# A change to a kernel

A Trainium2 kernel in raw Bass. Each change is traced through the code before it is run; then its result is given, and at the end why.

## The inputs

From the reference program:

~~~python
D_MODEL = 1024
BATCH = 1
SEQ = 512
DEPTH = 2
SSM_WIDTH = D_MODEL // 2
SSM_GROUP = 16
SSM_GROUPS = SSM_WIDTH // SSM_GROUP
SSM_STATE = 64
POOL_WIDTH = D_MODEL // 2
POOL_WINDOWS = (2, 4, 8, 16)
POOL_GROUP = POOL_WIDTH // len(POOL_WINDOWS)
HEAD_DIM = 64
N_HEADS = (D_MODEL // 2) // HEAD_DIM
N_KV_HEADS = 2
GQA_GROUP = N_HEADS // N_KV_HEADS
ATTN_WIDTH = N_HEADS * HEAD_DIM
KV_WIDTH = N_KV_HEADS * HEAD_DIM
BRANCH_WIDTH = D_MODEL // 2
N_BRANCH = 3
CMP_BLOCK = 32
CMP_STRIDE = 16
CMP_HIDDEN = 256
SEL_BLOCK = 64
SEL_TOP = 16
WINDOW = 512
Q_BLOCK = 64
ROPE_THETA = 10000.0
FF_HIDDEN = -(-8 * D_MODEL // (3 * 256)) * 256
DEEPNORM_ALPHA = (2 * DEPTH) ** 0.25
DEEPNORM_BETA = (8 * DEPTH) ** -0.25
LN_EPS = 1e-5
NEG = -1e30
IN_SIZES = (SSM_WIDTH, POOL_WIDTH, ATTN_WIDTH) + (KV_WIDTH,) * 6 + (3 * N_HEADS, N_BRANCH * D_MODEL)
IN_WIDTH = sum(IN_SIZES)
IN_OFFSETS = tuple(sum(IN_SIZES[:i + 1]) for i in range(len(IN_SIZES) - 1))
~~~

The reference program's inputs, by name, type and shape:

~~~text
x: float32 [1, 512, 1024]
positions: int32 [1, 512]
w_in: float32 [2, 1024, 5400]
ssm_a_re: float32 [2, 32, 64]
ssm_a_im: float32 [2, 32, 64]
ssm_log_dt: float32 [2, 32]
ssm_b_re: float32 [2, 32, 64, 16]
ssm_b_im: float32 [2, 32, 64, 16]
ssm_c_re: float32 [2, 32, 16, 64]
ssm_c_im: float32 [2, 32, 16, 64]
ssm_d: float32 [2, 512]
ssm_w_glu: float32 [2, 512, 1024]
pool_w: float32 [2, 4, 128, 128]
pool_scale: float32 [2, 512]
cmp_pos: float32 [2, 2, 32, 64]
cmp_w1: float32 [2, 2, 2048, 256]
cmp_b1: float32 [2, 2, 256]
cmp_w2: float32 [2, 2, 256, 64]
w_branch: float32 [2, 3, 512, 1024]
w_out: float32 [2, 1024, 1024]
ln_g: float32 [2, 2, 1024]
ln_b: float32 [2, 2, 1024]
ffn_w_in: float32 [2, 1024, 5632]
ffn_w_out: float32 [2, 2816, 1024]
~~~

## The kernel

This version passes the check below. Parts that the changes do not touch are left out, as marked.

~~~python
import math
from contextlib import ExitStack
import numpy as np
import concourse.bass as bass
from concourse import mybir
D, S, L, P = 1024, 512, 2, 128
KD = D // P
FF = 2816
KF = FF // P
HD, CH, NCMP, CSTR = 64, 256, 31, 16
NP = 32
SG, SC, SN = 32, 16, 64
TAP, NCH = 8, S // 8
GP = SG // 2
ALPHA = (2 * L) ** 0.25
# ... lines 16 to 24 left out
NA1, NA2, NB1, NB2, NGL, NC, NO, NF, NG = 6, 4, 2, 4, 4, 10, KD, 2 * KF, KF
# ... lines 26 to 31 left out
OC = OGL + NGL
OO = OC + 2 * NC
OF = OO + NO
OG = OF + NF
NSLAB = OG + NG
# ... lines 37 to 41 left out
for _n, _w in (("are", GP), ("aim", GP), ("ldt", GP), ("bre", GP * SC), ("bim", GP * SC), ("cre", GP * SC),
               ("cim", GP * SC), ("dsk", SG), ("psc", 4), ("b1", 4), ("wg", KD * 32), ("wpool", 4 * P),
# ... lines 44 to 53 left out
def build_program(nc, wstream, w1s, smalls, norms, consts, xin, pos, out):
# ... lines 55 to 59 left out
    ADD, SUB, MUL, MAX, MIN = ALU.add, ALU.subtract, ALU.mult, ALU.max, ALU.min
# ... lines 61 to 65 left out
    def place(name, at, shape, dt=f32):
        n = 1
        for d in shape[1:]:
            n *= d
        used[name] = (at, at + n)
        return nc.alloc_sbuf_tensor_at(name, shape, dt, offset=base + 4 * at)
# ... lines 72 to 80 left out
    xf_at = top[0]
    top[0] += KD * S
    xh = own("xh", [P, KD, S], f32r)
    xl = own("xl", [P, KD, S], f32r)
    raw = own("raw", [P, 2, 1024])
    whi = own("whi", [P, 2, 1024], f32r)
    wlo = own("wlo", [P, 2, 1024], f32r)
    big_at = top[0]
    top[0] += 2 * KF * S
# ... lines 90 to 95 stand in the diff
    nsl = place("nsl", big_at + 10240, [P, 4, S], f32r)
    plh = place("plh", xf_at, [P, 4, S], f32r)
    pll = place("pll", xf_at + 2048, [P, 4, S], f32r)
    glh = place("glh", big_at + 16384, [P, 4, S], f32r)
    gll = place("gll", big_at + 18432, [P, 4, S], f32r)
    upool = place("upool", big_at + 20480, [P, 4, S])
    ys_at = top[0]
    ysh = own("ysh", [P, 4, S], f32r)
    ysl = own("ysl", [P, 4, S], f32r)
    mgh = place("mgh", ys_at, [P, KD, S], f32r)
    mgl = place("mgl", big_at + 12288, [P, KD, S], f32r)
# ... lines 107 to 113 left out
    nrm = own("nrm", [P, L, 32])
# ... lines 115 to 122 left out
    pa = place("pa", big_at + 8192, [P, 10, S])
    at = big_at + 8192 + 10 * S
# ... lines 125 to 143 left out
    assert at <= big_at + 20480, at - big_at
    at = big_at + 4096
# ... lines 146 to 148 left out
    assert at <= big_at + 6144
    yfm = place("yfm", big_at + 6144, [P, 4, S])
    at = xf_at
# ... lines 152 to 156 left out
    at = big_at + 8192
# ... lines 158 to 160 left out
    assert at <= big_at + 8192 + 6 * S
    vmat_b = place("vmat_b", big_at + 2048, [P, 2, 4, TAP * SC])
    u8_d = place("u8_d", big_at + 8192 + 6 * S, [P, 8, NCH])
# ... lines 164 to 166 left out
    ksh_c = place("ksh_c", big_at + 20480, [P, S])
# ... lines 168 to 170 left out
    at = ys_at
# ... lines 172 to 176 left out
    hid = place("hid", big_at + 20480 + 1024, [P, 4, 2 * NP])
    hgt = place("hgt", big_at + 20480 + 1280, [P, 4, 2 * NP])
    hidt = place("hidt", big_at + 20480 + 1536, [P, CH])
    rt1 = place("rt1", big_at + 20480 + 512, [P, S])
    rt2 = place("rt2", big_at + 20480 + 1024, [P, S])
    at = big_at + 12288
# ... lines 183 to 188 left out
    qraw_a = place("qraw_a", big_at + 11776, [P, S])
    qsh_a = place("qsh_a", big_at + 3584, [P, S])
    pc_a = place("pc_a", big_at + 10880, [P, 4, 2, NP])
    qraws = (qraw_a, qraw_b)
    qhi = place("qhi", big_at + 19200, [P, S], f32r)
    qlo = place("qlo", big_at + 19712, [P, S], f32r)
# ... lines 195 to 200 left out
    assert at <= big_at + 20480
# ... lines 202 to 207 left out
    tg2 = place("tg2", big_at + 20480, [P, 2, S])
# ... lines 209 to 216 left out
    with ctx:
# ... lines 218 to 220 left out
        raw_loaded = [sem("raw_loaded_even"), sem("raw_loaded_odd")]
        hi_ready, lo_ready, slab_done = sem("hi_ready"), sem("lo_ready"), sem("slab_done")
# ... lines 223 to 226 left out
        w1_in = [sem("w1_keys_in"), sem("w1_values_in")]
# ... lines 228 to 257 left out
        t_psum, ln_var, ln_sd, ln_scalars, ln_first, ln_second, xt_psum, ln_x = (
            sem(n) for n in ("t_psum", "ln_var", "ln_sd", "ln_scalars", "ln_first", "ln_second", "xt_psum", "ln_x"))
# ... lines 260 to 263 left out
        def tile_bank(fh, t):
            return 4 + t if fh == 0 else t
# ... lines 266 to 312 left out
        def _(sp):
            sp.dma_start(raw[:, 0, :], wstream[0, :, :]).then_inc(raw_loaded[0], 16)
            sp.wait_ge(x_hi, 2)
            sp.dma_start(raw[:, 1, :], wstream[1, :, :]).then_inc(raw_loaded[1], 16)
            with sp.Fori(0, L * NSLAB // 2 - 1) as h:
                for s in range(2):
                    sp.wait_ge(lo_ready, h * 2 + (s + 3))
                    sp.dma_start(raw[:, s, :], wstream[ds(h * 2 + (s + 2), 1), :, :].rearrange("a p n -> p (a n)"))\
                        .then_inc(raw_loaded[s], 16)
            for half in range(2):
                for g in range(4):
                    if g % 2 == 0:
                        sp.wait_ge(ln_x, (2 * L - 1) * 8 + 2 * half + g // 2 + 1)
                    else:
                        sp.wait_ge(x_ready, 2 * L * 8 + 2 * half + g // 2 + 1)
                    part = slice(2 * half, 2 * half + 2), slice(2 * P * g, 2 * P * g + 2 * P)
                    sp.dma_start(out[:, part[0], part[1]], xt[:, part[0], part[1]]).then_inc(out_done, 16)
            sp.wait_ge(out_done, 128)
        @block.gpsimd
        def _(pool):
            def wait(signal, value):
                pool.drain()
                pool.wait_ge(signal, value)
                pool.tensor_tensor(carry[:, 0:1], carry[:, 1:2], carry[:, 1:2], ADD)
# ... lines 337 to 345 left out
            wait(x_in[3], 16)
# ... lines 347 to 354 left out
            def cmul(orr, oi, ar, ai, br, bi, t1, t2):
# ... lines 356 to 358 left out
                tt(orr, t1, t2, SUB)
                pool.drain()
                tt(t1, ar, bi, MUL)
                tt(t2, ai, br, MUL)
                pool.drain()
                return tt(oi, t1, t2, ADD)
            for l in range(L):
                if l:
                    wait(mix_ready, l * 4 + 1)
                    load_head(l)
                    load_small(l)
                def load_w1():
                    for j in range(2):
                        pool.dma_start(w1[:, j, :], w1s[ds(l * 2 + j, 1), :, :].rearrange("a p n -> p (a n)")).then_inc(w1_in[j], 16)
                if l:
                    wait(slab_done, l * NSLAB + 2)
                    load_w1()
                if l:
                    wait(ln_x, l * 16)
                    for t in range(4):
                        pool.dma_start(scr_x[:, t, :], xt[:, t, :]).then_inc(x_stored, 16)
                wait(sincos_ready, l + 1)
                pool.memset(php[:, 0, 0, :], 1.0)
                pool.memset(php[:, 1, 0, :], 0.0)
                pool.memset(eph[:, 0, :, 0:1], 1.0)
                pool.memset(eph[:, 1, :, 0:1], 0.0)
                for w in (1, 2, 4):
                    lo, n = slice(1, w + 1), slice(w + 1, 2 * w + 1)
                    pr, pi = bc(php[:, 0, w, :], 1, w), bc(php[:, 1, w, :], 1, w)
                    cmul(php[:, 0, n, :], php[:, 1, n, :], php[:, 0, lo, :], php[:, 1, lo, :], pr, pi, lam[:, 0, lo, :], lam[:, 1, lo, :])
                    pool.drain()
                tt(lam[:, 0, :, :], php[:, 0, :, :], rp[:, :, :], MUL)
                tt(lam[:, 1, :, :], php[:, 1, :, :], rp[:, :, :], MUL).then_inc(lam_ready, 1)
                if l == 0:
                    wait(slab_done, 4)
                    load_w1()
# ... lines 395 to 408 left out
                def shift_q(j):
                    slab = first_slab(j - 1)
                    wait(act_out_freed, l * ACT_OUTS + 2 + (slab + 1))
# ... lines 412 to 419 left out
                for t in range(4):
                    wait(slab_done, l * NSLAB + OC + 15 + t + 3)
                    pool.dma_start(xt[:, t, :], (scr_x if l else xin)[:, t, :]).then_inc(x_back, 16)
        @block.tensor
        def _(pe):
            def products(bank, slot, blocks, hi, lo, first=True, last=True):
                for i, (blk, k) in enumerate(blocks):
                    wh = whi[:, slot, blk * P:blk * P + P]
                    wl = wlo[:, slot, blk * P:blk * P + P]
                    pe.matmul(ps[:, bank, :], wh, hi[:, k, :], start=first and i == 0, stop=False)
                    pe.matmul(ps[:, bank, :], wh, lo[:, k, :], start=False, stop=False)
                    m = pe.matmul(ps[:, bank, :], wl, hi[:, k, :], start=False, stop=last and i == len(blocks) - 1)
                return m
            def x_slab(h, c, bank, freed, o):
                pe.wait_ge(lo_ready, h * 2 + (c + 3))
                pe.wait_ge(freed, o)
                products(bank, c % 2, [(k, k) for k in range(KD)], xh, xl).then_inc(slab_done, 1)
            def x_quarter(n, half, g, x_before):
                cols = slice(2 * P * half, 2 * P * half + 2 * P)
# ... lines 439 to 445 stand in the diff
                return m
            def residual(n, fh):
                if n % 2 == 0 and fh == 0:
                    pe.wait_ge(x_back, (n // 2 + 1) * 64)
                for t in range(4):
# ... lines 451 to 468 stand in the diff
                        for t in range(2):
                            x = pe.transpose(ps[:, turned_bank(half, g), 2 * P * m + P * t:2 * P * m + P * t + P],
                                             rt[:, 2 * half + t, 2 * P * g + P * m:2 * P * g + P * m + P], ident)
                    x.then_inc(xt_psum, 1)
            def to_tokens(n, at, pairs, hi, lo, freed, taken, each, rt):
                for fh in range(2):
                    if fh:
                        pe.wait_ge(dve_out_freed, freed)
                    residual(n, fh)
                    for s in range(pairs - 2 * fh):
                        c = at + fh * pairs + s
                        pe.wait_ge(lo_ready, c + 3)
# ... lines 481 to 521 stand in the diff
                wg = smv("wg", KD, 32)
                for k in range(KD):
                    m = pe.matmul(ps[32 * (k % 4):32 * (k % 4) + 32, 7, :].rearrange("p (t j) -> p t j", j=P), wg[:, k, :],
                                  xt[:, :, P * k:P * k + P], start=k < 4, stop=k >= 4)
                m.then_inc(qgate_psum, 1)
                pe.wait_ge(consts_in, 48)
                pe.wait_ge(act_out_freed, ao + 2 + 6)
                for v in range(2):
                    for t in range(4):
                        m = pe.transpose(ps[:, 2 + v, P * t:P * t + P], pa[:, 4 + v, P * t:P * t + P], ident)
# ... lines 532 to 712 left out
                def part_slab(n, k0, k1):
                    if k0 == 0:
                        pe.wait_ge(lo_ready, l * NSLAB + (n + 3))
                        pe.wait_ge(act_out_freed, ao + (n + 2))
                    m = products(6, n % 2, [(k, k) for k in range(k0, k1)], xh, xl, k0 == 0, k1 == KD)
                    if k1 == KD:
                        m.then_inc(slab_done, 1)
# ... lines 720 to 728 left out
                part_slab(OB1 + 11, 0, KD)
# ... lines 730 to 735 left out
                for i in range(32):
# ... lines 737 to 751 left out
                    if j < 3 or u < 6:
                        at, k0, k1 = unit_part(j, u)
                        part_slab(first_slab(j) + at, k0, k1)
# ... lines 755 to 766 left out
                with pe.Fori(0, NGL // 2) as i:
# ... lines 768 to 770 left out
                    for c in range(2):
                        pe.wait_ge(lo_ready, h * 2 + (c + 3))
                        pe.wait_ge(dve_out_freed, do + DGL + i * 4 + (2 * c + 2))
                        products(2 * c, c, four, ysh, ysl)
                        products(2 * c + 1, c, four_up, ysh, ysl).then_inc(slab_done, 1)
                pe.wait_ge(mix_ready, l * 4 + 5)
                pe.wait_ge(dve_out_freed, do + DC + 2)
                for c in range(2 * NC):
# ... lines 779 to 784 left out
                    pe.wait_ge(lo_ready, l * NSLAB + OC + c + 3)
# ... lines 786 to 791 left out
                    hi, lo = {0: (plh, pll), 1: (glh, gll), 4: (nsh, nsl)}[q]
                    products(bank, c % 2, four, hi, lo)
                    products(bank + 1, c % 2, four_up, hi, lo).then_inc(slab_done, 1)
                to_tokens(l * 2, l * NSLAB + OO, KD // 2, mgh, mgl, do + 4 + DF, mg_ready, lambda s: l * 4 + s + 1, xt)
                first_pair(l * 2 + 1, l * NSLAB + OF, xt)
                for c in (2, 3):
                    x_slab(hl_ + OF // 2, c, c, dve_out_freed, do + DF + (c + 1))
                with pe.Fori(0, NF // 4 - 1) as i:
                    for c in range(4):
                        h = hl_ + OF // 2 + 2 + i * 2
                        x_slab(h, c, c, dve_out_freed, do + DF + 4 + i * 4 + (c + 1))
                to_tokens(l * 2 + 1, l * NSLAB + OG, KF // 2, hh, hl, do + 4 + DVE_OUTS, ff_ready, lambda s: l * KF + 2 * s + 2, xt)
            turn_back(2 * L - 1, 1, xt)
        @block.scalar
        def _(act):
            def split_hi(h, c):
# ... lines 808 to 813 stand in the diff
                pair = slice(2 * half, 2 * half + 2)
                act.wait_ge(ln_var, n * 2 + half + 1)
                act.activation(lnrs[:, pair], lnrs[:, pair], ACT.Sqrt).then_inc(ln_sd, 1)
# ... lines 817 to 823 stand in the diff
            def gained(n, half, g, rt, last):
                if last and g % 2:
                    return
                act.wait_ge(xt_psum, n * 8 + 4 * half + g + 1)
                for m in range(2):
                    at = n % 2 * 16 + 2 * g + m
                    gain, shift = nrm[:, n // 2, at:at + 1], nrm[:, n // 2, at + 8:at + 9]
                    src = ps[:, turned_bank(half, g), 2 * P * m:2 * P * m + 2 * P].rearrange("p (t j) -> p t j", j=P)
                    x = act.activation(token_view(rt, half, g)[:, m, :, :], src, ACT.Identity, bias=shift, scale=gain)
                x.then_inc(ln_x, 1)
            def ln_part(n, next_slab, rt):
# ... lines 835 to 847 stand in the diff
            def x_part(buf, q):
                return buf[:, 2 * (q // 2):2 * (q // 2) + 2, 4 * P * (q % 2):4 * P * (q % 2) + 4 * P].rearrange("p t (m j) -> p m t j", j=P)
            def x_blocks(buf, q):
                return buf[:, 4 * (q % 2):4 * (q % 2) + 4, 2 * P * (q // 2):2 * P * (q // 2) + 2 * P].rearrange("p m (t j) -> p m t j", j=P)
            for q in range(4):
                part = slice(2 * (q // 2), 2 * (q // 2) + 2), slice(4 * P * (q % 2), 4 * P * (q % 2) + 4 * P)
                act.dma_start(xt[:, part[0], part[1]], xin[:, part[0], part[1]]).then_inc(x_in[q], 16)
            for q in range(4):
                act.wait_ge(x_in[q], 16)
                act.activation(x_blocks(xh, q), x_part(xt, q), ACT.Copy).then_inc(x_hi, 1)
                if q == 0:
                    split_hi(0, 0)
            split_hi(0, 1)
            for l in range(L):
                hl_ = l * (NSLAB // 2)
                ao = l * ACT_OUTS
                def a1_split(i):
                    split_hi(hl_ + i // 2, i % 2 + 1)
                def a1_out(i):
                    slab_out(hl_ + i // 2, i % 2)
                    act.activation(pa[:, i, :], ps[:, i % 2 if i > 1 else 4 + i, :], ACT.Copy).then_inc(act_out_freed, 1)
# ... lines 869 to 908 left out
                act.activation(gqt[:, :], ps[:, 7, :], ACT.Copy).then_inc(qgate_copied, 1)
                load_z2(0, 1)
                act.wait_ge(vtok_psum, l * 2 + 2)
                act.activation(vtok[:, :, :, :].rearrange("p v t d -> p (v t d)"), ps[:, 2:4, :].rearrange("p b n -> p (b n)"), ACT.Copy)\
                   .then_inc(vtok_ready, 1)
                def a2_split(i):
                    split_hi(hl_ + (OA2 + i - i % 2) // 2, i % 2 + 1)
                def a2_out(i):
                    slab_out(hl_ + (OA2 + i - i % 2) // 2, i % 2)
                    for t in range(TAP):
                        x = act.activation(pa[:, 6 + i, t * NCH:(t + 1) * NCH],
                                           ps[:, i % 2, :].rearrange("p (n t) -> p t n", t=TAP)[:, TAP - 1 - t, :], ACT.Copy)
# ... lines 921 to 929 left out
                def s5_turned(b):
                    act.wait_ge(vt_psum, b + 1)
                    act.activation(vt[:, :, :, :].rearrange("p q g n -> p (q g n)"), ps[:, 4:6, :].rearrange("p b n -> p (b n)"), ACT.Copy)\
                       .then_inc(vt_ready, 1)
                def s5_kernels(b):
                    act.wait_ge(ka_psum, b + 1)
                    for g in range(4):
                        x = act.activation(kam[:, 2 * g:2 * g + 2, :], ps[2 * SC * g:2 * SC * g + SC, 2:4, 0:P], ACT.Copy)
# ... lines 938 to 962 left out
                for j in range(2):
                    rows = slice(64 * j, 64 * j + 2 * NP)
                    x = act.activation(hidt[rows, :], ps[rows, 6, 0:CH], ACT.Copy)
                x.then_inc(hid_copied, 1)
                def s5_outputs(b, j):
# ... lines 968 to 970 left out
                    for par in range(2):
                        src = ps[:, 3 + 4 * par if j == 3 else 6 + par, 0:256]
                        x = act.activation(y8[:, :, :, :].rearrange("p t (g q) c -> p q g t c", q=2)[:, par, :, :, :],
                                           src.rearrange("p (g t c) -> p g t c", g=4, t=4), ACT.Copy)
                    x.then_inc(y8_ready, 1)
                def y_back(b, j, bank):
                    act.wait_ge(yt_psum, b + 1)
                    act.activation(yfm[:, j, :].rearrange("p (h t n) -> p h t n", h=2, t=4),
                                   ps[:, bank, :].rearrange("p (t h n) -> p h t n", h=2, t=4), ACT.Copy).then_inc(yfm_in, 1)
                def b1_split(i):
                    split_hi(hl_ + OB1 // 2, i)
                def u_out(i, n, bank):
                    slab_out(hl_, n)
                    act.activation(upool[:, i, :], ps[:, bank, :], ACT.Copy).then_inc(act_out_freed, 1)
# ... lines 985 to 987 left out
                def query_out(j, n, bank):
                    slab_out(hl_, n)
                    act.activation(att_bufs(j)[0][:, :], ps[:, bank, :], ACT.Copy, scale=SCALE).then_inc(act_out_freed, 1)
# ... lines 991 to 1050 left out
                def scale(i):
                    n = P * (i % 8 // 2 + 1)
                    act.wait_ge(s_ratio, l * 32 + (i + 1))
                    act.activation(prob[:, i % 3, 0, 0:n], prob[:, i % 3, 0, 0:n], ACT.Copy, scale=tiny[:, 52 + 2 * (i % 3):53 + 2 * (i % 3)])\
                       .then_inc(p_first, 1)
                def heads_out(j):
                    act.wait_ge(o_psum, l * 4 + (j + 1))
                    act.activation(nsh[:, j, :], ps[:, 7, :], ACT.Copy).then_inc(o_hi, 1)
# ... lines 1059 to 1063 left out
                def mix_hi(g):
                    act.wait_ge(mix_psum, l * 4 + (g + 1))
                    act.activation(plh[:, g, :], ps[:, mix_bank(g), :], ACT.Copy, scale=smv("psc")[:, g:g + 1]).then_inc(mix_hi_ready, 1)
                for i in range(32):
# ... lines 1068 to 1071 left out
                    if u < 4:
                        act.activation(probt[:, i % 2, :, 0:w], ps[:, 2, 0:2 * w].rearrange("p (v n) -> p v n", v=2), ACT.Copy).then_inc(pt_first, 1)
                    else:
                        act.activation(probt[:, i % 2, 0, 0:w], ps[:, 2, 0:w], ACT.Copy).then_inc(pt_first, 1)
# ... lines 1076 to 1083 left out
                    at, k0, k1 = unit_part(j, u)
                    n = first_slab(j) + at
                    if k0 == 0 and at < 3:
                        split_hi(hl_, n + 1)
# ... lines 1088 to 1096 left out
                    if u == 2:
                        act.wait_ge(cs_tpsum, b + 1)
                        act.activation(pct[:, :], ps[0:2 * NP, 3, :], ACT.Copy).then_inc(cs_tready, 1)
                        act.wait_ge(ygelu_ready, b + 1)
                        act.activation(ysh[:, j, :].rearrange("p (n t) -> p n t", t=TAP), ygt[:, :].rearrange("p (t n) -> p n t", n=NCH), ACT.Copy, scale=0.5)\
                           .then_inc(ys_hi, 1)
                    if j < 3 and at and k1 == KD:
# ... lines 1104 to 1110 left out
                with act.Fori(0, NGL // 2) as i:
                    h = hl_ + OGL // 2 + i
                    for c in range(2):
                        split_hi(h, c + 1)
# ... lines 1115 to 1117 left out
                        act.activation(glh[:, ds(i * 2 + c, 1), :].rearrange("p a n -> p (a n)"), gv[:, :], ACT.Copy, scale=0.5).then_inc(glu_hi, 1)
                def merged_hi(pr):
                    act.wait_ge(mg_raw, l * 4 + pr + 1)
                    act.activation(mgh[:, 2 * pr:2 * pr + 2, :], acc[:, :, :], ACT.Copy, scale=0.5 / ALPHA).then_inc(mg_hi, 1)
                for c in range(2 * NC):
                    split_hi(hl_ + OC // 2, c + 1)
                    if c % 5 == 3:
                        slab_out(hl_ + OC // 2, c)
                        act.activation(tg2[:, :, :].rearrange("p b n -> p (b n)"), ps[:, 0:2, :].rearrange("p b n -> p (b n)"), ACT.Tanh, scale=0.5)\
# ... lines 1127 to 1136 stand in the diff
                        if not (first and c == 0):
                            split_hi(h, c + 1)
                        if c % 2 == 0:
                            slab_out(h, c)
                            act.activation(ft[:, c // 2, :], ps[:, f_bank(first, c), :], ACT.Tanh, scale=0.5).then_inc(ff_tanh, 1)
                        else:
                            act.wait_ge(ff_raw, l * KF + i * 2 + (c // 2 + 1))
                            act.activation(hh[:, ds(i * 2 + c // 2, 1), :].rearrange("p a n -> p (a n)"), fb[:, c // 2, :], ACT.Copy, scale=0.5 / ALPHA)\
                               .then_inc(ff_hi, 1)
# ... lines 1146 to 1159 stand in the diff
                return dve.tensor_tensor(o, a, b, op)
            def cmul(orr, oi, ar, ai, br, bi, t1, t2, conj=False, neg_i=False):
                tt(t1, ar, br, MUL)
                tt(t2, ai, bi, MUL)
                dve.drain()
                tt(orr, t1, t2, ADD if conj else SUB)
                dve.drain()
                tt(t1, ar, bi, MUL)
                tt(t2, ai, br, MUL)
                dve.drain()
                if neg_i:
                    return dve.scalar_tensor_tensor(oi, t1, -1.0, t2, MUL, SUB)
                return tt(oi, t1, t2, SUB if conj else ADD)
            def cmul4(orr, oi, ar, ai, br, bi, t, conj=False, taken=None):
# ... lines 1174 to 1180 left out
                tt(orr, t[0], t[1], ADD if conj else SUB)
                return tt(oi, t[2], t[3], SUB if conj else ADD)
            def turns(x, k):
                dve.tensor_scalar(k, x, 1.0 / (2 * math.pi), MAGIC, MUL, ADD)
                dve.drain()
                dve.tensor_scalar(k, k, MAGIC, None, SUB)
# ... lines 1187 to 1197 left out
            def first_stats(done):
                dve.wait_ge(slab_done, done)
                for t in range(4):
                    dve.bn_stats(lnst[:, t, 0, :], ps[:, tile_bank(0, t), :])
            def second_stats(n, t, done):
                if t < 3:
                    dve.wait_ge(t_psum, n * 3 + t + 1)
                else:
                    dve.wait_ge(slab_done, done)
# ... lines 1207 to 1219 left out
            def halves(n, half, g, rt, last):
                if last:
                    if g % 2:
                        dve.wait_ge(xt_psum, n * 8 + 4 * half + g + 1)
                        for m in range(2):
                            at = n % 2 * 16 + 2 * g + m
                            src = ps[:, turned_bank(half, g), 2 * P * m:2 * P * m + 2 * P].rearrange("p (t j) -> p t j", j=P)
                            x = dve.tensor_scalar(token_view(rt, half, g)[:, m, :, :], src, nrm[:, n // 2, at:at + 1], nrm[:, n // 2, at + 8:at + 9], MUL, ADD)
                        x.then_inc(x_ready, 1)
                    return
                dve.wait_ge(ln_x, n * 8 + 4 * half + g + 1)
                x, hi = token_view(rt, half, g), block_view(xh, half, g)
                dve.tensor_copy(hi, x)
                dve.drain()
# ... lines 1234 to 1240 stand in the diff
                second_stats(n, 0, next_slab + 2)
                second_stats(n, 1, next_slab + 2)
                variances(0)
# ... lines 1244 to 1254 stand in the diff
                    scalars(n, 1)
# ... lines 1256 to 1266 stand in the diff
            dve.memset(tiny[:, 1:2], 0.0).then_inc(slab_done, 2)
            dve.memset(tiny[:, 2:3], 0.0).then_inc(act_out_freed, 2)
            dve.memset(tiny[:, 3:4], 0.0).then_inc(dve_out_freed, 4)
            dve.memset(tiny[:, 5:6], 0.0).then_inc(o_ready, 1)
            dve.memset(tiny[:, 6:7], 0.0).then_inc(mix_ready, 1)
            dve.memset(tiny[:, 7:8], 0.0).then_inc(y8_ready, 1)
            dve.memset(tiny[:, 8:9], 0.0).then_inc(q_ready, 1)
            dve.memset(tiny[:, 9:10], 0.0).then_inc(mg_tanh, 1)
            def angles():
# ... lines 1276 to 1288 left out
            for q in range(4):
                dve.wait_ge(x_hi, q + 1)
                v = slice(4 * (q % 2), 4 * (q % 2) + 4), slice(2 * P * (q // 2), 2 * P * (q // 2) + 2 * P)
                x = xt[:, 2 * (q // 2):2 * (q // 2) + 2, 4 * P * (q % 2):4 * P * (q % 2) + 4 * P].rearrange("p t (m j) -> p m t j", j=P)
                four = "p m (t j) -> p m t j"
                tt(xl[:, v[0], v[1]].rearrange(four, j=P), x, xh[:, v[0], v[1]].rearrange(four, j=P).bitcast(f32), SUB).then_inc(x_ready, 2)
                if q == 0:
                    split_lo(0, 0)
            split_lo(0, 1)
            for l in range(L):
                hl_ = l * (NSLAB // 2)
                ao = l * ACT_OUTS
                def a1_lo(i):
                    split_lo(hl_ + i // 2, i % 2 + 1)
# ... lines 1303 to 1339 left out
                def a2_lo(i):
                    split_lo(hl_ + (OA2 + i - i % 2) // 2, i % 2 + 1)
                def coefficients():
                    dve.wait_ge(lam_ready, l + 1)
                    dve.tensor_scalar(st[:, 5, :], lam[:, 0, 1, :], 1.0, None, SUB)
# ... lines 1345 to 1405 left out
                def b1_lo(i):
                    split_lo(hl_ + OB1 // 2, i)
                def key_parts():
# ... lines 1409 to 1411 left out
                    tt(krl[:, :, :], kro[:, :, :], krh[:, :, :].bitcast(f32), SUB)
# ... lines 1413 to 1478 left out
                def query_parts(j):
# ... lines 1480 to 1483 left out
                    tt(qlos[j][:, :], q[:, :], qhis[j][:, :].bitcast(f32), SUB).then_inc(q_ready, 1)
                mc, sc, al = tiny[:, 0:8], tiny[:, 8:16], tiny[:, 16:24]
# ... lines 1486 to 1493 left out
                def compressed_shift(j):
# ... lines 1495 to 1498 left out
                    tt(pc[:, :, :, :], pc[:, :, :, :], per_column(mc), SUB).then_inc(cs_shift, 1)
                def compressed_scale(j):
# ... lines 1501 to 1506 left out
                    tt(al.rearrange("p (t v) -> p t v", v=2), sc.rearrange("p (t v) -> p t v", v=2), gq[:, :, 6 * j:6 * j + 4:3], MUL)
                    dve.drain()
                    tt(pc[:, :, :, :], pc[:, :, :, :], per_column(al), MUL)
# ... lines 1510 to 1526 left out
                def heads_low(j):
                    dve.wait_ge(o_hi, l * 4 + (j + 1))
                    tt(nsl[:, j, :], ps[:, 7, :], nsh[:, j, :].bitcast(f32), SUB).then_inc(o_ready, 1)
# ... lines 1530 to 1540 left out
                def gelu_low(j):
                    dve.wait_ge(ys_hi, l * 4 + (j + 1))
                    dve.scalar_tensor_tensor(ysl[:, j, :].rearrange("p (n t) -> p n t", t=TAP), ygt[:, :].rearrange("p (t n) -> p n t", n=NCH), 0.5,
                                             ysh[:, j, :].rearrange("p (n t) -> p n t", t=TAP).bitcast(f32), MUL, SUB).then_inc(ys_ready, 1)
# ... lines 1545 to 1550 left out
                split_lo(hl_, OAT)
# ... lines 1552 to 1559 left out
                def pool_means(g):
# ... lines 1561 to 1564 left out
                    dve.scalar_tensor_tensor(pla[:, g, w:S], v[:, w:S], 1.0 / w, upool[:, g, w:S], MUL, SUB)
                    dve.drain()
                    return tt(pla[:, g, 0:w], v[:, 0:w], upool[:, g, 0:w], SUB)
                def mix_low(g):
                    dve.wait_ge(mix_hi_ready, l * 4 + (g + 1))
                    dve.scalar_tensor_tensor(pll[:, g, :], ps[:, mix_bank(g), :], smv("psc")[:, g:g + 1], plh[:, g, :].bitcast(f32), MUL, SUB)\
                       .then_inc(mix_ready, 1)
                for i in range(32):
                    j, u = i // 8, i % 8
                    at, k0, k1 = unit_part(j, u)
# ... lines 1575 to 1586 left out
                    if k0 == 0 and at < 3:
                        split_lo(hl_, first_slab(j) + at + 1)
# ... lines 1589 to 1614 left out
                with dve.Fori(0, NGL // 2) as i:
                    h = hl_ + OGL // 2 + i
                    for c in range(2):
                        split_lo(h, c + 1)
# ... lines 1619 to 1622 left out
                        dve.scalar_tensor_tensor(gll[:, o, :].rearrange("p a n -> p (a n)"), gv[:, :], 0.5,
                                                 glh[:, o, :].rearrange("p a n -> p (a n)").bitcast(f32), MUL, SUB).then_inc(glu_ready, 1)
                        dve.drain()
                        dve.memset(tiny[:, 0:1], 0.0).then_inc(dve_out_freed, 2)
                def low_parts(pr):
                    dve.wait_ge(mg_hi, l * 4 + pr + 1)
                    dve.scalar_tensor_tensor(mgl[:, 2 * pr:2 * pr + 2, :], acc[:, :, :], 0.5 / ALPHA, mgh[:, 2 * pr:2 * pr + 2, :].bitcast(f32), MUL, SUB)\
                       .then_inc(mg_ready, 1)
                for c in range(2 * NC):
                    h = hl_ + OC // 2
                    split_lo(h, c + 1)
# ... lines 1634 to 1643 left out
                                                 ps[:, 2 * q:2 * q + 2, :].rearrange(flat), ADD, MUL).then_inc(dve_out_freed, 2)
                    if q == 4:
                        slab_out(h, c)
                        dve.wait_ge(mg_tanh, l * 4 + pr + 2)
                        dve.scalar_tensor_tensor(tmp[:, :, :].rearrange(flat), tg2[:, :, :].rearrange(flat), 1.0,
                                                 ps[:, 2:4, :].rearrange(flat), ADD, MUL).then_inc(dve_out_freed, 4)
                    if q in (1, 4):
                        dve.drain()
                        x = tt(acc[:, :, :], acc[:, :, :], tmp[:, :, :], ADD)
# ... lines 1653 to 1665 stand in the diff
                    for c in range(4):
                        if not (first and c == 0):
                            split_lo(h, c + 1)
                        p = c // 2
                        if c % 2 == 0:
                            dve.wait_ge(ff_tanh, l * KF + i * 2 + (p + 1))
                            dve.scalar_tensor_tensor(fa[:, p, :], ft[:, p, :], 1.0, ps[:, f_bank(first, c), :], ADD, MUL)
                        else:
                            dve.drain()
                            slab_out(h, c)
                            tt(fb[:, p, :], fa[:, p, :], ps[:, f_bank(first, c), :], MUL).then_inc(ff_raw, 1)
                            dve.wait_ge(ff_hi, l * KF + i * 2 + (p + 1))
                            o = ds(i * 2 + p, 1)
                            dve.scalar_tensor_tensor(hl[:, o, :].rearrange("p a n -> p (a n)"), fb[:, p, :], 0.5 / ALPHA,
                                                     hh[:, o, :].rearrange("p a n -> p (a n)").bitcast(f32), MUL, SUB).then_inc(ff_ready, 1)
                            dve.drain()
                            dve.memset(tiny[:, 0:1], 0.0).then_inc(dve_out_freed, 2)
# ... lines 1683 to 1689 stand in the diff
    w_in, w_br = v["w_in"], v["w_branch"]
    heads = np.concatenate([np.r_[h * HD:(h + 1) * HD] for j in range(4) for h in (j, j + 4)])
    stream = np.zeros((L, NSLAB, P, 8, P), f)
    def chunks(w, cols):
        return w[:, cols].reshape(-1, P, len(cols)).transpose(1, 0, 2)
    for l in range(L):
        n = 0
        def put(*parts):
            nonlocal n
# ... lines 1699 to 1742 left out
        for i in range(KF):
# ... lines 1744 to 1746 left out
        assert n == NSLAB
    w1s = v["cmp_w1"].reshape(L * 2, 16, P, CH).transpose(0, 2, 1, 3).reshape(L * 2, P, 16 * CH)
    sm = np.zeros((L, P, NSM), f)
    def fill(name, x):
        a, b = SM[name]
        sm[:, :, a:b] = x.reshape(L, P, b - a)
    def by_state(x):
        return np.moveaxis(x.reshape(L, GP, 2 * SN, *x.shape[3:]), 1, 2)
    fill("are", by_state(v["ssm_a_re"]))
    fill("aim", by_state(v["ssm_a_im"]))
    fill("ldt", by_state(np.broadcast_to(v["ssm_log_dt"][:, :, None], (L, SG, SN))))
# ... lines 1758 to 1761 left out
    dsk = np.zeros((L, P, SG), f)
    dsk[:, 0:SC, :] = v["ssm_d"].reshape(L, SG, SC).transpose(0, 2, 1)
    fill("dsk", dsk)
    fill("psc", v["pool_scale"].reshape(L, 4, P).transpose(0, 2, 1))
    fill("b1", v["cmp_b1"].reshape(L, 4, P).transpose(0, 2, 1))
    g24 = [2304 + b * 8 + kv * 4 + j for j in range(4) for kv in range(2) for b in range(3)]
    wg = np.zeros((L, P, KD, 32), f)
    wg[:, :, :, 0:24] = v["w_in"][:, :, g24].reshape(L, KD, P, 24).transpose(0, 2, 1, 3)
    fill("wg", wg)
    fill("wpool", v["pool_w"].transpose(0, 2, 1, 3))
    fill("w2", v["cmp_w2"].reshape(L, 4, P, HD).transpose(0, 2, 1, 3))
    fill("pos", v["cmp_pos"].reshape(L, 2, 16, P).transpose(0, 3, 1, 2))
    norms = np.zeros((P, L, 32), f)
    for w in range(2):
        norms[:, :, 16 * w:16 * w + 8] = v["ln_g"][:, w].reshape(L, KD, P).transpose(2, 0, 1)
        norms[:, :, 16 * w + 8:16 * w + 16] = v["ln_b"][:, w].reshape(L, KD, P).transpose(2, 0, 1)
# ... lines 1778 to 1803 left out
    xin = v["x"][0].T.reshape(KD, P, 4, P).transpose(1, 2, 0, 3).reshape(P, 4, D)
    return {"wstream": stream.reshape(L * NSLAB, P, 1024), "w1s": w1s, "smalls": sm, "norms": norms, "consts": cn,
            "xin": xin, "pos": v["positions"].astype(np.int32)}
def kernel(**inputs):
# ... lines 1808 to 1816 left out
    return np.ascontiguousarray(y.reshape(P, 4, KD, P).transpose(2, 0, 1, 3).reshape(D, S).T)[None]
~~~

## The check

Each version is built for the chip and then run in the instruction-level simulator with its race detector on. The run must end, and the outputs must be finite and agree with the reference within bounds. A version can fail by a data race, a semaphore race, a deadlock, NaN or inf, wrong values, a read of memory that it has not written, or a refusal by the build. The simulator fills memory that was never written with NaN and refuses most reads of bytes that still belong to an earlier tile.

## Change 1, to the kernel above

~~~diff
--- before.py
+++ after.py
@@ -90,6 +90,8 @@
     hh = place("hh", big_at, [P, KF, S], f32r)
     hl = place("hl", big_at + KF * S, [P, KF, S], f32r)
     gates = place("gates", big_at, [P, 16, S])
+    whi_end = place("whi_end", big_at, [P, 3, 1024], f32r)
+    wlo_end = place("wlo_end", big_at + 3072, [P, 3, 1024], f32r)
     xt = place("xt", xf_at, [P, 4, D])
     w1 = place("w1", big_at, [P, 2, 16 * CH])
     nsh = place("nsh", big_at + 8192, [P, 4, S], f32r)
@@ -439,7 +441,10 @@
                 dst = ps[:, 4 + n % 2, cols]
                 pe.wait_ge(x_ready, x_before + 4 * half + g + 1)
                 for k in (2 * g, 2 * g + 1):
-                    wh, wl = whi[:, n % 2, k * P:k * P + P], wlo[:, n % 2, k * P:k * P + P]
+                    if x_before:
+                        wh, wl = whi_end[:, 1 + n % 2, k * P:k * P + P], wlo_end[:, 1 + n % 2, k * P:k * P + P]
+                    else:
+                        wh, wl = whi[:, n % 2, k * P:k * P + P], wlo[:, n % 2, k * P:k * P + P]
                     pe.matmul(dst, wh, xh[:, k, cols], start=k == 0, stop=False)
                     pe.matmul(dst, wh, xl[:, k, cols], start=False, stop=False)
                     m = pe.matmul(dst, wl, xh[:, k, cols], start=False, stop=k == KD - 1)
@@ -451,18 +456,17 @@
                     for m in range(4):
                         pe.matmul(ps[:, tile_bank(fh, t), P * m:P * m + P], xt[:, t, P * (4 * fh + m):P * (4 * fh + m) + P], ident,
                                   start=m == 0, stop=False, is_transpose=True)
-            def token_products(slot, fh, t, k0, hi, lo, last):
+            def token_products(high, low, fh, t, k0, hi, lo, last):
                 dst = ps[:, tile_bank(fh, t), :]
                 for q in range(2):
                     a, b = hi[:, k0 + q, P * t:P * t + P], lo[:, k0 + q, P * t:P * t + P]
-                    wh, wl = whi[:, slot, S * q:S * q + S], wlo[:, slot, S * q:S * q + S]
+                    wh, wl = high[:, S * q:S * q + S], low[:, S * q:S * q + S]
                     pe.matmul(dst, a, wh, start=False, stop=False)
                     pe.matmul(dst, a, wl, start=False, stop=False)
                     m = pe.matmul(dst, b, wh, start=False, stop=last and q == 1)
                 return m
             def turn_back(n, half, rt):
-                if half == 0 or n == 2 * L - 1:
-                    pe.wait_ge(ln_first, n + half + 1)
+                pe.wait_ge(ln_first, n * 2 + half + 1)
                 pe.wait_ge(ln_second, n * 4 + 2 + 2 * half)
                 for g in range(4):
                     for m in range(2):
@@ -481,41 +485,54 @@
                         if fh == 0:
                             pe.wait_ge(taken, each(s))
                         for t in range(4):
-                            m = token_products(c % 2, fh, t, 2 * s, hi, lo, fh == 0 and s == pairs - 1)
+                            m = token_products(whi[:, c % 2, :], wlo[:, c % 2, :], fh, t, 2 * s, hi, lo, fh == 0 and s == pairs - 1)
                         m.then_inc(slab_done, 1)
                 a, b = at + 2 * pairs - 2, at + 2 * pairs - 1
+                ah, al = whi[:, a % 2, :], wlo[:, a % 2, :]
+                bh, bl = whi_end[:, 0, :], wlo_end[:, 0, :]
                 k = 2 * pairs - 4
                 pe.wait_ge(lo_ready, a + 3)
                 for t in (0, 1):
-                    token_products(a % 2, 1, t, k, hi, lo, False)
+                    token_products(ah, al, 1, t, k, hi, lo, False)
                 pe.wait_ge(lo_ready, b + 3)
                 for t in (0, 1):
-                    token_products(b % 2, 1, t, k + 2, hi, lo, True).then_inc(t_psum, 1)
+                    token_products(bh, bl, 1, t, k + 2, hi, lo, True).then_inc(t_psum, 1)
                 for t in (2, 3):
-                    m = token_products(a % 2, 1, t, k, hi, lo, False)
+                    m = token_products(ah, al, 1, t, k, hi, lo, False)
                 m.then_inc(slab_done, 1)
-                token_products(b % 2, 1, 2, k + 2, hi, lo, True).then_inc(t_psum, 1)
+                token_products(bh, bl, 1, 2, k + 2, hi, lo, True).then_inc(t_psum, 1)
                 turn_back(n, 0, rt)
-                token_products(b % 2, 1, 3, k + 2, hi, lo, True).then_inc(slab_done, 1)
-            def first_pair(n, at, rt):
-                pe.wait_ge(lo_ready, at + 3)
+                token_products(bh, bl, 1, 3, k + 2, hi, lo, True).then_inc(slab_done, 1)
+            def first_slabs():
+                pe.wait_ge(lo_ready, 3)
                 for g in range(4):
-                    x_quarter(at, 0, g, n * 8)
-                if n:
-                    turn_back(n - 1, 1, rt)
-                pe.wait_ge(lo_ready, at + 4)
+                    x_quarter(0, 0, g, 0)
+                pe.wait_ge(lo_ready, 4)
                 for g in range(4):
-                    x_quarter(at + 1, 0, g, n * 8)
+                    x_quarter(1, 0, g, 0)
                 for c in range(2):
                     for g in range(4):
+                        m = x_quarter(c, 1, g, 0)
+                    m.then_inc(slab_done, 1)
+            def first_pair(n, at, rt):
+                pe.wait_ge(lo_ready, at + 4)
+                for c, g in ((0, 0), (0, 1), (1, 0), (1, 1), (0, 2), (1, 2), (0, 3), (1, 3)):
+                    x_quarter(at + c, 0, g, n * 8)
+                turn_back(n - 1, 1, rt)
+                for g in range(4):
+                    for c in range(2):
                         m = x_quarter(at + c, 1, g, n * 8)
-                    m.then_inc(slab_done, 1)
+                        if g == 3:
+                            m.then_inc(slab_done, 1)
             ident = cnv("ident")
             for l in range(L):
                 hl_ = l * (NSLAB // 2)
                 ao = l * ACT_OUTS
                 do = l * DVE_OUTS
-                first_pair(l * 2, l * NSLAB, xt)
+                if l:
+                    first_pair(l * 2, l * NSLAB, xt)
+                else:
+                    first_slabs()
                 for i in range(2, NA1):
                     x_slab(hl_ + i // 2, i % 2, i % 2, act_out_freed, ao + (i + 1))
                 pe.wait_ge(small_in, l * 16 + 16)
@@ -808,6 +825,16 @@
                 act.wait_ge(raw_loaded[c % 2], (h + (c // 2 + 1)) * 16)
                 act.wait_ge(slab_done, h * 2 + (c + 1))
                 act.activation(whi[:, c % 2, :], raw[:, c % 2, :], ACT.Copy).then_inc(hi_ready, 1)
+            def split_end_hi(c, slot, free):
+                act.wait_ge(raw_loaded[c % 2], (c // 2 + 1) * 16)
+                act.wait_ge(slab_done, free + 3)
+                act.activation(whi_end[:, slot, :], raw[:, c % 2, :], ACT.Copy).then_inc(hi_ready, 1)
+            def stage_splits(at, pairs, last):
+                b = at + 2 * pairs - 1
+                split_end_hi(b, 0, b - 3)
+                if not last:
+                    split_end_hi(b + 1, 1, b - 3)
+                    split_end_hi(b + 2, 2, b - 3)
             def slab_out(h, c):
                 act.wait_ge(slab_done, h * 2 + (c + 3))
             def deviations(n, half):
@@ -817,7 +844,7 @@
             def normalized(n, half, rt):
                 act.wait_ge(ln_scalars, n * 2 + half + 1)
                 for t in (2 * half, 2 * half + 1):
-                    for fh in (0, 1) if half and n < 2 * L - 1 else (1,):
+                    for fh in (0, 1) if t == 2 and n < 2 * L - 1 else (1,):
                         x = act.activation(rt[:, t, S * fh:S * fh + S], ps[:, tile_bank(fh, t), :], ACT.Identity,
                                            bias=lnnb[:, t:t + 1], scale=lnrs[:, t:t + 1])
                     x.then_inc(ln_second, 1)
@@ -835,13 +862,9 @@
                 last = n == 2 * L - 1
                 deviations(n, 0)
                 normalized(n, 0, rt)
-                if not last:
-                    split_hi(0, next_slab)
                 for g in range(4):
                     gained(n, 0, g, rt, last)
                 deviations(n, 1)
-                if not last:
-                    split_hi(0, next_slab + 1)
                 normalized(n, 1, rt)
                 for g in range(4):
                     gained(n, 1, g, rt, last)
@@ -1127,10 +1150,11 @@
                            .then_inc(mg_tanh, 1)
                     if c % 5 == 0 and c:
                         merged_hi(c // 5 - 1)
-                for c in range(1, NO):
+                for c in range(1, NO - 1):
                     split_hi(0, l * NSLAB + OO + c)
                     if c == 1:
                         merged_hi(3)
+                stage_splits(l * NSLAB + OO, KD // 2, False)
                 ln_part(l * 2, l * NSLAB + OF, xt)
                 def ff_pairs(h, i, first):
                     for c in range(4):
@@ -1146,14 +1170,18 @@
                 ff_pairs(hl_ + OF // 2, 0, True)
                 with act.Fori(0, NF // 4 - 1) as i:
                     ff_pairs(hl_ + OF // 2 + 2 + i * 2, i + 1, False)
-                for c in range(1, NG):
+                for c in range(1, NG - 1):
                     split_hi(0, l * NSLAB + OG + c)
+                stage_splits(l * NSLAB + OG, KF // 2, l == L - 1)
                 ln_part(l * 2 + 1, (l + 1) * NSLAB, xt)
         @block.vector
         def _(dve):
             def split_lo(h, c):
                 dve.wait_ge(hi_ready, h * 2 + (c + 1))
                 dve.tensor_tensor(wlo[:, c % 2, :], raw[:, c % 2, :], whi[:, c % 2, :].bitcast(f32), SUB).then_inc(lo_ready, 1)
+            def split_end_lo(c, slot):
+                dve.wait_ge(hi_ready, c + 1)
+                dve.tensor_tensor(wlo_end[:, slot, :], raw[:, c % 2, :], whi_end[:, slot, :].bitcast(f32), SUB).then_inc(lo_ready, 1)
             def slab_out(h, c):
                 dve.wait_ge(slab_done, h * 2 + (c + 3))
             def tt(o, a, b, op):
@@ -1234,7 +1262,7 @@
                 tt(block_view(xl, half, g), x, hi.bitcast(f32), SUB).then_inc(x_ready, 1)
             def ln_part(n, next_slab, rt):
                 def first_columns(half):
-                    for t in (2 * half, 2 * half + 1):
+                    for t in (2 * half, 2 * half + 1) if half == 0 or last else (3,):
                         x = dve.tensor_scalar(rt[:, t, 0:S], ps[:, tile_bank(0, t), :], lnmv[:, t, 0:1], lnrs[:, t:t + 1], SUB, MUL)
                     x.then_inc(ln_first, 1)
                 last = n == 2 * L - 1
@@ -1244,11 +1272,8 @@
                 scalars(n, 0)
                 first_columns(0)
                 second_stats(n, 2, next_slab + 2)
-                if not last:
-                    split_lo(0, next_slab)
                 halves(n, 0, 0, rt, last)
-                if last:
-                    halves(n, 0, 1, rt, last)
+                halves(n, 0, 1, rt, last)
                 second_stats(n, 3, next_slab + 2)
                 variances(1)
                 if last:
@@ -1256,11 +1281,10 @@
                     first_columns(1)
                     halves(n, 0, 3, rt, last)
                 else:
-                    halves(n, 0, 1, rt, last)
+                    halves(n, 0, 2, rt, last)
                     scalars(n, 1)
-                    for g in (2, 3):
-                        halves(n, 0, g, rt, last)
-                    split_lo(0, next_slab + 1)
+                    halves(n, 0, 3, rt, last)
+                    first_columns(1)
                 for g in range(4):
                     halves(n, 1, g, rt, last)
             dve.memset(tiny[:, 0:1], 0.0).then_inc(lo_ready, 2)
@@ -1653,13 +1677,18 @@
                         dve.drain()
                     if q == 4:
                         x.then_inc(mg_raw, 1)
-                def stage(at, pairs, last_low=False):
-                    for c in range(1, 2 * pairs):
+                def stage(at, pairs, last_low=False, last=False):
+                    b = at + 2 * pairs - 1
+                    for c in range(1, 2 * pairs - 1):
                         if c == pairs + 1:
                             first_stats(at + pairs + 2)
                         split_lo(0, at + c)
                         if c == 1 and last_low:
                             low_parts(3)
+                    split_end_lo(b, 0)
+                    if not last:
+                        split_end_lo(b + 1, 1)
+                        split_end_lo(b + 2, 2)
                 stage(l * NSLAB + OO, KD // 2, True)
                 ln_part(l * 2, l * NSLAB + OF, xt)
                 def ff_pairs(h, i, first):
@@ -1683,7 +1712,7 @@
                 ff_pairs(hl_ + OF // 2, 0, True)
                 with dve.Fori(0, NF // 4 - 1) as i:
                     ff_pairs(hl_ + OF // 2 + 2 + i * 2, i + 1, False)
-                stage(l * NSLAB + OG, KF // 2)
+                stage(l * NSLAB + OG, KF // 2, last=l == L - 1)
                 ln_part(l * 2 + 1, (l + 1) * NSLAB, xt)
 def packed(v):
     f = np.float32
~~~

### Trace

1. Hunks in order.
 - Two names: `whi_end` at `big_at` (3 x 1024 words, words 0 to 3071) and `wlo_end` at `big_at + 3072` (words 3072 to 6143), both f32r.
 - `x_quarter` reads slots 1 and 2 of them when `x_before` is nonzero.
 - `token_products` takes weight views; `turn_back` waits for `ln_first` at `n * 2 + half + 1`.
 - `to_tokens` takes its last slab from slot 0; `first_pair` splits into `first_slabs` (n = 0) and a new order for n > 0.
 - ScalarE gains `split_end_hi` and `stage_splits`, loses the two splits in `ln_part`, and leaves tile 3's first columns to VectorE.
 - VectorE gains `split_end_lo`, reorders `halves`, `scalars` and `first_columns`, and extends `stage`.
 - Gpsimd has no hunk.

2. Slab counts. `slab_done` and `lo_ready` both start at 2. `split_end_hi(b, 0, b - 3)` waits for `slab_done >= b`, so slabs 0 to b-3 are complete. PE needs only `lo_ready >= b` for slab b-3, and that comes from the split of slab b-3. Is there a cycle? ScalarE splits b, b+1 and b+2 once slab b-3 is done, while PE goes on to b-2 and a = b-1, whose splits were made earlier in program order. PE then waits for `lo_ready >= b + 3`, supplied by `split_end_lo(b, 0)`. No cycle is seen there.

3. Raw slots. The SP loop reloads raw for slab c+2 after `lo_ready >= c + 3`, meaning slab c's low split is over. `split_end_hi(b+2, 2, ...)` uses `raw[:, (b+2) % 2, :]`, refilled after b's low split, and waits for `raw_loaded` at `((b+2)//2 + 1) * 16`. The count fits. The first later `split_hi` in `ff_pairs`, with first true and c = 1, takes slab OF+2, so no slab is skipped or split twice. In the last layer's OG stage b is the final slab and `last` suppresses both extra splits.

4. Do the new slots overwrite live `hh` in the OG stage? `hh` block k covers words 512k to 512k+511, so slots 0, 1, 2 high are blocks 0-1, 2-3, 4-5, and low are 6-7, 8-9, 10-11. With pairs = 11, the second pass reads block pair 2s at slab at+11+s; b-3 = at+18 is s = 7, blocks 14 and 15. The remaining slabs read 16 to 21. All reads of blocks 0 to 11 are finished when `slab_done >= b`. `hl` starts at word 11264, clear of word 6143.

5. The OO stage, pairs = 4: operands are `mgh` at `ys_at` and `mgl` at word 12288, neither below 6144. `gates` covers words 0 to 8191; its access lines are partly left out, but completion of at+4 follows all four `mg_ready` waits of the first pass, and VectorE makes the last of those increments after the merge. Afterwards `hh` block 0 is written once `ff_raw` is raised, after VectorE's `slab_out(h, 1)` for slab OF+1. PE matmuls complete in program order, so slots 1 and 2 have been read by then. This FF reuse is closed by that slab wait.

6. Layer norm signals. `ln_first` now rises twice per n, giving n*2+1 and n*2+2, as `turn_back` expects, and for n = 3 it also rises twice. `ln_second` rises once per tile, four per n. `normalized` handles tile 2 in both halves and tile 3 only for fh = 1; VectorE's `first_columns(1)` does tile 3 with fh = 0 from bank 7. Banks 6, 2 and 3 on ScalarE do not meet bank 7. PE's eight half-0 quarters in `first_pair(n, ...)` need `x_ready` n*8+4, which comes from `halves(n - 1, 0, 0..3)`, all before `first_columns(1)`. No mutual wait appears.

7. PSUM in `first_pair`: banks 4 and 5 are written, formerly tiles 0 and 1 of fh = 0. `first_columns(0)` read them earlier on VectorE, before the `x_ready` increment that PE waits for. Interleaving c = 0 and c = 1 uses separate banks, and each half starts its own columns at k = 0 after the other half's group in that bank has ended. The accumulation survives.

8. Who else writes words 0 to 6143 around the layer boundary? `w1 = place("w1", big_at, [P, 2, 16 * CH])` spans 2 x 4096 = 8192 words, all of both new buffers. Gpsimd fills it for l = 1 by `wait(slab_done, l * NSLAB + 2)` then `load_w1()`. The value NSLAB+2 means slabs 0 to NSLAB-1 are complete: the OG stage's slab b = NSLAB-1, raised by the last `token_products(bh, bl, 1, 3, ...)`. It says nothing about slabs NSLAB and NSLAB+1.

9. Those two slabs are now read from these bytes. For l = 1, `first_pair(2, NSLAB, xt)` calls `x_quarter` with `x_before` = 16, so PE reads `whi_end[:, 1 + n % 2, ...]` and `wlo_end` there. With g = 0 and half = 0 it waits for `x_ready >= 17`, and half 1 runs later still. The slabs' own increments, to NSLAB+3 and NSLAB+4, come at the end. Slot 1 high is words 1024 to 2047 and slot 2 is 2048 to 3071, within `w1[:, 0, :]`; low slots 1 and 2 are words 4096 to 6143, within `w1[:, 1, :]`.

10. Could another gpsimd wait delay the load? Before it stand `wait(mix_ready, 5)`, `load_head` and `load_small`. The visible `mix_ready` wait concerns layer 0's mixing, long past. `wait(ln_x, l * 16)` comes after `load_w1()`. Nor does PE wait for `w1_in` before `first_pair`; such a wait could only put the overwrite first. The DMAs therefore have no order against the PE reads. The Trainium skill, on its DMA page, gives the completion semaphore as the ordering a kernel author has; none joins these two accesses.

11. Timing makes it concrete. After slab NSLAB-1, VectorE still has statistics, scalars and half 1 to do, while PE must hold slots 1 and 2 through both halves. Gpsimd is released at the start of that stretch and its 4 MiB of writes begin meanwhile. Before the change `x_quarter` read `whi` and `wlo`, outside `big_at`, which explains the old threshold.

12. Weighing. The layer 0 part looks sound as printed. At the start of layer 1 the `w1` DMA writes SBUF bytes that PE still reads, with no ordering on any schedule. Wrong products would follow in the values, but the race detector is expected to meet the overlapping accesses first. The forecast is a data race between `load_w1()` and `first_pair`'s reads of the end slots.

Verdict before the run: it fails with a data race (chance of passing: 4 in 100).

### Result

The version failed with a data race.

~~~text
RaceCondition: Single-core race (core 0)
WRITE(w1_60) without proper synchronization with prior op READ(whi_end_57) which is PE instruction #4471, but this WRITE is only synchronized with PE instructions through #4469. The current op is SDMA packets on SWDGE queue 0 (qPoolDynamic) engines 0,1,2,3,4,5,6,7,8,9,10,11,12,13,14,15 (#29 on engine 0).
Prior Instruction I-4641 :  PE Matmult out=[dt.float32@ps_set+2048:[[4096, 128], [1, 256]]] in=[dt.float32r@xl_50_set:[[4096, 128], [1, 256]], dt.float32r@whi_end_57_set+1024:[[3072, 128], [1, 128]]] start_tensor_calc=False stop_tensor_calc=False tile_size=(128, 128) tile_position=(0, 0) 
Current Instruction I-420 :  PL DMACopy out=[dt.float32@w1_60_set:[[8192, 128], [1, 4096]]] in=[dt.float32@w1s_set+1048576:[[4096, 128], [1, 4096]]] queue=qPoolDynamic mode=Copy oob_is_err=True cce_op=AluOpType.bypass single_packet=False ant_dge_precooked=False  update:S[w1_keys_in]+=16
~~~

## Trying a fix

Steps 8 to 11 found this fault. The write is `load_w1()` for l = 1, j = 0 (`w1s` offset 1048576), ordered only through PE #4469; the read is PE #4471, slot 1 of `whi_end` (offset 1024) with `xl`, into bank 4 (offset 2048). Gpsimd must wait two slabs longer, until `slab_done` reaches NSLAB + 4.

~~~diff
--- before.py
+++ after.py
@@ -374,5 +374,5 @@
                         pool.dma_start(w1[:, j, :], w1s[ds(l * 2 + j, 1), :, :].rearrange("a p n -> p (a n)")).then_inc(w1_in[j], 16)
                 if l:
-                    wait(slab_done, l * NSLAB + 2)
+                    wait(slab_done, l * NSLAB + 4)
                     load_w1()
                 if l:
~~~

`slab_done` starts at 2, so NSLAB + 4 counts slabs NSLAB and NSLAB + 1, whose increments sit on the last half 1 matmuls of `first_pair`. Every PE read of the end slots precedes them, and the splits precede those reads. Nothing printed in `first_pair` waits for gpsimd, so no deadlock is expected. The left-out `turned_bank`, the earlier writes to bank 5 and the left-out placements could still hide a second fault. Chance of passing: 85 in 100.

The patched version passed the check.

The run confirms that the two-slab-later wait cures the fault; it was not run on a chip. "Every PE read of the end slots" holds only at this layer boundary: layer 1's own OO and OG stages read them again later. The patch gives up starting `load_w1()` beside the products of slabs NSLAB and NSLAB+1, and the `scr_x` copies queue behind it. No other printed place needs mending; layer 0 already waits for 4.

## Why change 1 failed

The rule comes from the code's overlap and from the Trainium skill's architecture page: engines run independently, and unsynchronised access to the same memory is a real hazard. A refill must be ordered after the last read of the bytes it replaces. Before the change the last operand that PE read from those bytes ahead of the refill was `hh`, and the same threshold covered its last reads; `hl` starts at word 11264, beyond `w1`. On a chip the weights could be overwritten before PE reads them.

The trace in hindsight. The forecast was right. Step 9 decided it, with step 8: the slots lie inside `w1`, and their reads come after the count NSLAB+2. Step 10 closed the other visible waits. The message confirms slot 1 of `whi_end` against the j = 0 load; the slot 2 and `wlo_end` overlaps follow from the code but are not named. The `gates` argument in step 5 rested partly on left-out lines; the patched version keeps those buffers and the check reports nothing.

To carry over. When operands move into a region that is later refilled, check that the order which guards the refill, here one semaphore value, covers the last read of the moved operands and not only the last read of the region's old tenants.
